# A change to a kernel

A Trainium2 kernel in raw Bass. Each change is traced through the code before it is run; then its result is given, and at the end why.

## The inputs

From the reference program:

~~~python
D_MODEL = 1024
BATCH = 1
SEQ = 256
DEPTH = 1
HEAD_DIM = 64
N_HEADS_FOX = 8
N_HEADS_MOBA = 8
FOX_WIDTH = N_HEADS_FOX * HEAD_DIM
MOBA_WIDTH = N_HEADS_MOBA * HEAD_DIM
MIX_WIDTH = FOX_WIDTH + MOBA_WIDTH
IN_WIDTH = 3 * FOX_WIDTH + 3 * MOBA_WIDTH + N_HEADS_FOX
Q_BLOCK = 128
MOBA_BLOCK = 256
MOBA_TOPK = 3
MOBA_Q_CHUNK = 64
NUM_BUCKETS = 32
MAX_DISTANCE = 128
N_EXPERTS = 32
TOP_K = 4
D_EXPERT = D_MODEL
SWIGLU_LIMIT = 7.0
SWIGLU_ALPHA = 1.702
EXPERT_ROW_BLOCK = 128
RMS_EPS = 1e-6
D_FF = 2816
F_GROUPS = 4
F_GROUP_CH = 128
F_WIDTH = F_GROUPS * F_GROUP_CH
DA_HEADS = 4
DA_HEAD_DIM = 64
DA_V_DIM = 2 * DA_HEAD_DIM
QK_WIDTH = DA_HEADS * 2 * DA_HEAD_DIM
V_WIDTH = DA_HEADS * DA_V_DIM
GATE_WIDTH = 2 * D_MODEL
IN_WIDTH_2 = F_WIDTH + 2 * QK_WIDTH + V_WIDTH + GATE_WIDTH
REL_BUCKETS = 32
REL_MAX_DIST = 128
NORM_EPS = 1e-6
SUBLN_EPS = 1e-5
_drawn_inputs = setup_inputs
def setup_inputs(seed=0):
    out = dict(first_inputs(seed))
    for name, value in second_inputs(seed + 1).items():
        if name != "x":
            out[name + "_2"] = value
    return out
def setup_inputs(seed=0):
    import zlib
    import numpy as np
    out = dict(_drawn_inputs(seed))
    spreads = {}
    factors = {'g_post_ffn': 3.39,
     'b_router': 2.841,
     'b_gate_up': 8.0,
     'b_down': 8.0,
     'ffn1_norm_2': 6.884,
     'mix_norm_2': 4.402,
     'lambda_q2_2': 37.52,
     'lambda_k2_2': 200.0,
     'subln_g_2': 179.325,
     'ffn2_norm_2': 29.562,
     'final_norm_2': 22.516,
     'rel_bias_2': 7.101,
     'lambda_k1_2': 4.118}
    for name, (base, spread) in spreads.items():
        noise = np.random.default_rng([zlib.crc32(name.encode()), seed]).standard_normal(out[name].shape)
        drawn = base * np.exp(spread * noise) if base else spread * noise
        out[name] = jnp.asarray(drawn.astype(out[name].dtype))
    for name, factor in factors.items():
        out[name] = (out[name] * factor).astype(out[name].dtype)
    return out
~~~

## The kernel

This version passes the check below. Parts that the changes do not touch are left out, as marked.

~~~python
import math
from contextlib import ExitStack
import concourse.bass as bass
import numpy as np
from concourse import mybir
F32 = mybir.dt.float32
F32R = mybir.dt.float32r
I32 = mybir.dt.int32
U32 = mybir.dt.uint32
ALU = mybir.AluOpType
ACT = mybir.ActivationFunctionType
AX = mybir.AxisListType.X
P = 128
T = 256
TT = T // P
D = 1024
KT = D // P
HALF = 512
DH = 64
NHEAD = 16
NE = 32
TOPK = 4
CH = 32
NCH = T // CH
INL = 3
QUARTERS = P // CH
QC = D // QUARTERS
GR = P
NGR = T // GR
DFF = 2816
FT = DFF // P
NEG = -1.0e30
LAMBDA_INIT = 0.8 - 0.6 * math.exp(-0.3 * 0)
# ... lines 34 to 39 stand in the diff
CAUSAL_BUCKETS = [1, 2, 3, 4, 5, 6, 7, 8, 9, 10, 11, 12, 13, 14, 15, 16, 19, 21, 24, 27, 31, 35, 40, 46, 52,
                  59, 67, 77, 87, 99, 113]
C_ID, C_FLIP, C_MASK, C_TRI, C_OH, C_IOTA, C_END = 0, 128, 256, 384, 896, 1152, 1280
R_C, R_GPM, R_GPF, R_F1, R_MN, R_F2, R_ADA, R_SUB, R_END = 0, 8, 16, 24, 32, 40, 48, 96, 97
def tables():
    k = np.zeros((P, C_END), np.float32)
    i = np.arange(P)
    k[:, C_ID:C_ID + P] = i[:, None] == i[None, :]
    k[:, C_FLIP:C_FLIP + P] = i[:, None] == P - 1 - i[None, :]
    k[:, C_MASK:C_MASK + P] = np.where(i[None, :] > i[:, None], NEG, 0.0)
    t = np.arange(T)
    for tt in range(TT):
        k[:, C_TRI + tt * T:C_TRI + (tt + 1) * T] = (tt * P + i)[:, None] <= t[None, :]
    bucket = np.searchsorted(CAUSAL_BUCKETS, T - 1 - t, side="right")
    k[:NE, C_OH:C_OH + T] = np.arange(NE)[:, None] == bucket[None, :]
    k[:, C_IOTA:C_IOTA + P] = i
    f = np.zeros((P, 5 * T), np.float32)
    for st in range(TT):
        a = 2 * np.pi * ((st * P + i)[:, None] * t[None, :] % T) / T
        f[:, st * 2 * T:st * 2 * T + T] = np.cos(a)
        f[:, st * 2 * T + T:(st + 1) * 2 * T] = np.sin(a)
    b = 2 * np.pi * (i[:, None] * i[None, :] % P) / P
    f[:, 4 * T:4 * T + P] = np.cos(b) / math.sqrt(T * P)
    f[:, 4 * T + P:5 * T] = -np.sin(b) / math.sqrt(T * P)
    return k, f
def two_blocks(nc, a, const1, const2, out):
    with ExitStack() as ctx:
        def sb(name, cols, parts=P, dt=F32):
            return ctx.enter_context(nc.sbuf_tensor(name, [parts, cols], dt))
        def last_address(cols):
            return nc.sbuf_base - 4 * cols
        def part(name, address, off, cols):
            return nc.alloc_sbuf_tensor_at(name, [P, cols], F32R, offset=address + 4 * off)
        sems = {}
        def sem(name):
            if name not in sems:
                sems[name] = ctx.enter_context(nc.semaphore(name))
            return sems[name]
        PS = ctx.enter_context(nc.psum_tensor("PS", [P, 8, HALF], F32))
        ring = sb("ring", SLOTS * SLAB)
        ring_at = last_address(SLOTS * SLAB)
        X = sb("X", TT * D)[:, :].rearrange("p (t d) -> p t d", t=TT)
        XNf = sb("XN", TT * D)
        xn_at = last_address(TT * D)
        XN = XNf[:, :].rearrange("p (t d) -> p t d", t=TT)
        ARENA_COLS = 16512
        rows_and_arena = sb("arena", KT * T + ARENA_COLS)
        ht_at = last_address(KT * T + ARENA_COLS)
        arena_at = ht_at + 4 * KT * T
        HTf, arena = rows_and_arena[:, 0:KT * T], rows_and_arena[:, KT * T:KT * T + ARENA_COLS]
        HT = HTf.rearrange("p (k t) -> p k t", k=KT)
        K1 = sb("ident", P)
        IOTA = sb("iota", P)
        ONES = sb("ones", P)
        VALS = sb("vals", 32 * 4)
        VC = sb("veccols", 104)
        AB = sb("adacols", 32)
        ST = sb("stats", 96)
        COND = sb("cond", 8)
        CNT = ctx.enter_context(nc.sbuf_tensor("counts", [1, NE + 3], I32))
        gate_dram = nc.dram_tensor("gate_rows", (2, D), F32, kind="Internal").ap()
        toeplitz_dram = nc.dram_tensor("toeplitz_rows", (8, 384), F32, kind="Internal").ap()
        def area(off, *shape, parts=P):
            n = int(np.prod(shape))
            assert off + n <= ARENA_COLS
            v = arena[0:parts, off:off + n]
            if len(shape) == 2:
                v = v.rearrange("p (a b) -> p a b", a=shape[0])
            elif len(shape) == 3:
                v = v.rearrange("p (a b c) -> p a b c", a=shape[0], b=shape[1])
            return v
        ident = K1[:, :]
        ones = ONES[:, :]
        BIAS2 = area(0, 4, TT, T)
        GGF = area(2048, D)
        GGM = area(3072, D)
        SCORE_BANKS = ((0, 1), (5, 6))
        ADA_BANK = (6, 6, 7, 7, 7, 7)
        TOEP = area(0, 8, T)
        QT = [area(4096, 4, T), area(6144, 4, T)]
        KTT = [area(5120, 4, T), area(7168, 4, T)]
        V = [area(8192, TT, HALF), area(9216, TT, HALF)]
# ... lines 122 to 146 left out
        YS = [area(14808 + HALF * c, HALF) for c in range(INL)]
        BGU_RAW = area(7168, HALF)
        BGU_PARTS = [part(f"bgu_{n}", arena_at, 7680 + HALF * j, HALF)[:, :] for j, n in enumerate(("high", "low"))]
# ... lines 150 to 171 left out
        SQUARES = area(10496, 2, HALF)
# ... lines 173 to 193 left out
        QT2, KT2, V2 = area(8192, 4, T), area(9216, 4, T), area(10240, TT, HALF)
# ... lines 195 to 204 left out
        MG = area(3072, HALF)
# ... lines 206 to 267 left out
        def piece_views(p):
            slab, kind, k0, n0 = pieces[p]
            nk, n = (KT, P) if kind == "T" else (2, HALF)
# ... lines 271 to 274 left out
        def unit(kind, slab, n0, eng, op, dst, tt=0, gate_tile=None, gate=0, guard=0):
# ... lines 276 to 303 left out
        q_units(WIN[0], HALF, KTT[0], "copy")
        v_units(WIN[1], 0, V[0])
        q_units(WIN[1], HALF, QT[1], "scale")
        q_units(WIN[2], 0, KTT[1], "copy")
        v_units(WIN[2], HALF, V[1])
# ... lines 309 to 311 left out
        wo1_pieces = [piece(WOUT, "tok", k, h * HALF) for k in range(0, KT, 2) for h in range(2)]
        wo1_done = len(pieces)
        down_pieces = []
        def ffn_units(base):
# ... lines 316 to 323 left out
            down_pieces.append([[piece(base + 6 + j, "tok", k, h * HALF) for k in range(0, min(KT, FT - j * KT), 2)
# ... lines 325 to 329 left out
        q_units(WIN2, HALF, QT2, "scale")
        q_units(WIN2 + 1, 0, KT2, "copy")
        v_units(WIN2 + 1, HALF, V2)
# ... lines 333 to 340 left out
        wo_pieces = [piece(WOUT2, "tok", k, h * HALF) for k in range(0, KT, 2) for h in range(2)]
# ... lines 342 to 348 left out
        for p, (slab, *_) in enumerate(pieces):
# ... lines 350 to 408 left out
        def _(sp):
# ... lines 410 to 431 left out
            def load(g):
# ... lines 433 to 443 left out
                if g == WIN[0]:
                    sp.dma_start(dst[:, :, 0:HALF], src[:, :, 0:HALF]).then_inc(sem("win_half"), 16)
                    dst, src = dst[:, :, HALF:D], src[:, :, HALF:D]
# ... lines 447 to 490 left out
        def _(pool):
# ... lines 492 to 550 left out
        def _(act):
# ... lines 552 to 570 left out
            def split_until(p):
                while split[0] <= p:
# ... lines 573 to 579 left out
                    w, high, _ = piece_views(q)
# ... lines 581 to 588 left out
            def copy_units(u0, u1):
                waiting = None
                for u in units[u0:u1]:
# ... lines 592 to 604 left out
                    src = PS[:, u["i"] % 4, 0:(T if u["kind"] == "T" else HALF)]
# ... lines 606 to 684 left out
            for p in range(NHEAD // 2 + 1):
# ... lines 686 to 689 left out
                if p < NHEAD // 2:
# ... lines 691 to 695 left out
                    for qt in range(TT):
                        keys = slice(P * qt, P * (2 * qt + 1))
                        for n, bank in enumerate(SCORE_BANKS[b]):
                            c = slice(2 * qt + n, 2 * qt + n + 1)
                            ins = f(PR[b][:, n, keys], PS[:, bank, keys], ACT.Exp, bias=m[:, c], accum_out=total_of[:, c])
# ... lines 701 to 724 left out
            for h in range(2):
                act.wait_ge(sem("htok_mm"), 3 + h)
                f(XN[:, 1, h * HALF:(h + 1) * HALF], PS[:, 2 + h, :]).then_inc(sem("htok_A"), 1)
# ... lines 728 to 742 left out
                act.wait_ge(sem("expert_down_mm"), n)
                f(YS[c % INL], PS[:, DOWN_BANK[c % INL], :]).then_inc(sem("y_A"), 1)
            with act.Fori(0, NE // ACT_TURN) as i:
                for q in range(ACT_TURN):
                    e = i * ACT_TURN + q
                    n = load_count(act, e)
                    chunks(act, n, e, gate, [sem("sig")])
                    chunks(act, n, e, selections(q % 2), [sem("sgt_sb")])
                    chunks(act, n, e, result, [sem("y_A")])
            with crowded(act):
                to_spare(act, ("sig", "sgt_sb", "y_A"))
                with act.Fori(0, NE) as e:
                    for c in range(INL, NCH):
                        gate(spare(e, c), c)
                        selections(0)(spare(e, c), c)
                        result(spare(e, c), c)
                act.wait_ge(sem("combined"), spare(NE - 1, NCH - 1))
            load_root()
            act.wait_ge(sem("combined"), done(NE))
            post_norm_and_norm(1, 2, VC[:, R_F1:R_F1 + 8], None)
            copy_units(m1[0], m2[0])
            split_until(down_done[0] - 1)
            load_root()
            norm(3, VC[:, R_MN:R_MN + 8], None)
            copy_units(m2[0], mv[0])
            act.wait_ge(sem("lam_dots"), 1)
            f(ST[0:1, 76:78], ST[0:1, 74:76], ACT.Exp).then_inc(sem("lam_exp"), 1)
            for g in range(4):
                act.wait_ge(sem("four_mm"), g + 1)
                f(YT[:, g, :], PS[:, 6 + g % 2, 0:T]).then_inc(sem("four_sb"), 1)
            split_until(PIECESV + 2)
            for t in range(8 + 2):
                if 2 <= t < 10:
                    s = t - 2
                    act.wait_ge(sem("diff_turned"), s + 1)
                    if s >= 2:
                        act.wait_ge(sem("diff_mixed"), s - 1)
                    f(PT2[:, s % 2, :], PS[:, 6 + s % 2, 0:T]).then_inc(sem("diff_turned_sb"), 1)
                if t < 8:
                    b = t % 3
                    act.wait_ge(sem("diff_max"), t + 1)
                    if t >= 3:
                        act.wait_ge(sem("diff_turned"), t - 2)
                    if t == 0:
                        act.wait_ge(sem("four_sb"), 4)
                        act.wait_ge(sem("four_mm"), 4)
                    for c in range(2):
                        ins = f(PD[b][:, c, :], PS[:, DIFF_BANKS[t % 2][c], 0:T], ACT.Exp,
                                bias=ST[:, 16 + 2 * b + c:17 + 2 * b + c],
                                accum_out=ST[:, 22 + 2 * b + c:23 + 2 * b + c])
                    ins.then_inc(sem("diff_exp"), 1)
            load_root()
            act.wait_ge(sem("diff_mixed"), 8)
            for s in range(8):
                f(area(11264 + s * P, P), PS[:, 4 + s // 4, (s % 4) * P:(s % 4 + 1) * P], ACT.Square,
                  accum_out=ST[:, 40 + s:41 + s]).then_inc(sem("sub_sums"), 1)
            act.wait_ge(sem("sub_scales"), 1)
            f(ST[:, 56:64], ST[:, 48:56], ACT.Sqrt).then_inc(sem("sub_sums"), 1)
            copy_units(mv[0], HALF_GATES)
            act.wait_ge(sem("sub_turned"), 2)
            f(OT[:, 2:4, :], PS[:, 7, :].rearrange("p (h t) -> p h t", h=2), scale=ST[:, 73:74]).then_inc(sem("sub_sb"), 1)
            copy_units(HALF_GATES, m3[0])
            for j in range(KT):
                act.wait_ge(sem("merged"), j + 1)
                f(MH[:, j, :], MSUM[j % 2]).then_inc(sem("merged_high"), 1)
            split_until(wo_done - 1)
            load_root()
            norm(4, VC[:, R_F2:R_F2 + 8], None)
            copy_units(m3[0], m4[0])
            split_until(len(pieces) - 1)
            load_root()
            norm(5, None, None)
        @block.tensor
        def _(pe):
            mm = nc.tensor.matmul
            def three(out_, lhs, rhs, first, last, **kw):
                mm(out_, lhs[0], rhs[0], start=first, stop=False, **kw)
                mm(out_, lhs[0], rhs[1], start=False, stop=False, **kw)
                return mm(out_, lhs[1], rhs[0], start=False, stop=last, **kw)
            def pair(bank, high, low, k, first, last):
# ... lines 823 to 828 stand in the diff
                for k in range(2):
                    ins = three(PS[:, bank, :], [x[:, kt0 + k, t0] for x in parts], (high[:, k, :], low[:, k, :]),
                                first and k == 0, last and k == 1, skip_group_check=True)
                return ins
            def tok_piece(p, parts, kt0, bank_of, first, last):
                pe.wait_ge(sem("split_low"), p + 1)
                for tt in range(TT):
                    ins = tok_rows(p, tt, parts, kt0, bank_of(tt), first, last)
                ins.then_inc(sem("piece_mm"), 1)
            def sum_rows(todo, parts, last_kt):
                for p, kt0, h in todo[:-4]:
                    tok_piece(p, parts, kt0, lambda tt: 4 + 2 * tt + h, kt0 == 0, kt0 == last_kt)
                for tt in range(TT):
                    for p, kt0, h in todo[-4:]:
                        if tt == 0:
                            pe.wait_ge(sem("split_low"), p + 1)
                        ins = tok_rows(p, tt, parts, kt0, 4 + 2 * tt + h, kt0 == 0, kt0 == last_kt)
                        if tt == 1:
                            ins.then_inc(sem("piece_mm"), 1)
                    if tt == 0:
                        ins.then_inc(sem("first_rows_mm"), 1)
            def unit_products(u0, u1, x, fresh=None):
                for u in units[u0:u1]:
                    new = fresh is not None and u["i"] - u0 < (1 if u["kind"] == "T" else 2)
                    if u["i"] >= 4:
                        prev = units[u["i"] - 4]
                        pe.wait_ge(sem("unit_" + prev["eng"]), prev["ordinal"])
                    if u["kind"] == "T":
                        p = u["pieces"][0]
                        pe.wait_ge(sem("split_low"), p + 1)
                        _, high, low = piece_views(p)
                        for k in range(KT):
                            if new:
                                pe.wait_ge(sem("ht_low"), KT * (fresh - 2) + max(k + 1, 2))
                            if u["op"] in SUMMED:
                                ins = pair(u["i"] % 4, high[:, k, :], low[:, k, :], k, k == 0, k == KT - 1)
                            else:
                                ins = three(PS[:, u["i"] % 4, 0:T], (high[:, k, :], low[:, k, :]), [part[:, k, :] for part in x],
                                            k == 0, k == KT - 1)
                        ins.then_inc(sem("piece_mm"), 1)
                    elif u["tt"] == 1:
                        for n, p in enumerate(u["pieces"]):
                            if new:
                                pe.wait_ge(sem("ht_low"), KT * (fresh - 2) + max(2 * n + 2, 4))
# ... lines 873 to 878 stand in the diff
                        ins = nc.tensor.transpose(PS[:, kt // 2, o:o + P], XN[:, tt, kt * P:(kt + 1) * P], ident)
                        if tt == 1 and kt % 2:
                            ins.then_inc(sem("norm_turned"), 1)
# ... lines 882 to 887 stand in the diff
            def ada_rows(part):
                slab_wait(pe, ADA[part])
                if part:
                    pe.wait_ge(sem("ada_row"), part)
                bank = ADA_BANK[part]
                w = slab_view(ADA[part])
                wide = part in (2, 5)
                mixed = w.rearrange("p k (j t i) -> p k j t i", j=KT, t=QUARTERS)
                for k in range(KT):
                    for t in range(QUARTERS):
                        dst = PS[CH * t:CH * (t + 1), bank, 0:QC]
                        ins = mm(dst if wide else dst.rearrange("p (j i) -> p j i", j=KT), COND[:, k:k + 1].to_broadcast([P, CH]),
                                 w[:, k, t * QC:(t + 1) * QC] if wide else mixed[:, k, :, t, :], start=k == 0, stop=k == KT - 1)
                ins.then_inc(sem("ada_rows_mm"), 1)
            pe.wait_ge(sem("vec_in"), 16 * 8)
            pe.wait_ge(sem("k_in"), 16)
            nc.tensor.transpose(PS[:, 7, 0:R_END], VROWS, ident[0:R_END, 0:R_END]).then_inc(sem("opening_mm"), 1)
            pe.wait_ge(sem("oh_in"), 32)
            mm(PS[0:8, 5, 0:T], RB1, OH, start=True, stop=True).then_inc(sem("opening_mm"), 1)
            pe.wait_ge(sem("opening_D"), 3)
# ... lines 908 to 913 stand in the diff
                for k in range(KT):
                    t = k % QUARTERS
                    ins = mm(PS[CH * t:CH * (t + 1), bank, 0:T], w[:, k, :], HT[:, k, :], start=k < QUARTERS, stop=k >= QUARTERS)
# ... lines 917 to 922 stand in the diff
            pe.wait_ge(sem("opening_D"), 2)
            for tt in range(TT):
                ins = mm(PS[:, 7, tt * 8:tt * 8 + 8], FPART[:, tt * P:(tt + 1) * P], FOUR_ID[:, 0:8], start=True, stop=True)
            ins.then_inc(sem("forget_mm"), 1)
            unit_products(m0[0] + 4, FORGET_SUM, (HTH1, HTL))
            pe.wait_ge(sem("forget_log"), 1)
            pe.wait_ge(sem("tri_in"), 32)
            for tt in range(TT):
                ins = mm(PS[0:8, 7, 0:T], FEX[:, 1, tt * 8:tt * 8 + 8], TRI[:, tt, :], start=tt == 0, stop=tt == 1)
            ins.then_inc(sem("forget_mm"), 1)
            unit_products(FORGET_SUM, m1[0], (HTH1, HTL))
            pe.wait_ge(sem("att_ready"), 2)
            pe.wait_ge(sem("unit_A"), m1[1])
            pe.wait_ge(sem("unit_D"), m1[2])
            pe.wait_ge(sem("mask_in"), 32)
            pe.wait_ge(sem("att_ready"), 1)
            def scores(p):
                kind, j, banks = p // 4, p % 4, SCORE_BANKS[p % 2]
                if p >= 2:
                    pe.wait_ge(sem("att_exp"), p - 1)
                if p == 4:
                    pe.wait_ge(sem("toep_in"), 16)
                for qt in range(TT):
                    keys = P * (qt + 1)
                    into = [PS[:, b, P * qt:P * qt + keys] for b in banks]
                    for n in range(2):
                        o = slice(DH * n, DH * (n + 1))
                        mm(into[n], QT[kind][o, j, qt * P:(qt + 1) * P], KTT[kind][o, j, 0:keys], start=True, stop=False)
                    for n in range(2):
                        h = 2 * p + n
                        if kind == 0:
                            for half in CUM_PARTS:
                                mm(into[n], ID_R[:, h:h + 1].to_broadcast([P, P]), half[:, 0:keys], start=False, stop=False)
                            ins = mm(into[n][:, qt * P:keys], ID_R, MASK_R, start=False, stop=True)
                        else:
                            ins = mm(into[n], FLIP, TOEP[:, h - 8, T - keys:T], start=False, stop=True)
                ins.then_inc(sem("att_mm"), 1)
            def mix(p):
                pe.wait_ge(sem("att_turned_sb"), p + 1)
                if MIX_BANK[p] == 4 and p:
                    pe.wait_ge(sem("mix_low"), p)
                kind, col = p // 4, (p % 4) * 2 * DH
                for seg, (kt, to, first, last) in enumerate(((0, slice(0, P), True, True), (0, slice(P, T), True, False),
                                                             (1, slice(P, T), False, True))):
                    for n in range(2):
                        ins = mm(PS[DH * n:DH * (n + 1), MIX_BANK[p], to], V[kind][:, kt, col + DH * n:col + DH * (n + 1)],
                                 PRT[:, n, seg * P:(seg + 1) * P], start=first, stop=last)
                ins.then_inc(sem("att_mixed"), 1)
            def turn_pair(p):
                pe.wait_ge(sem("att_norm"), p + 1)
                if p:
                    pe.wait_ge(sem("att_turned_sb"), p)
                for n in range(2):
                    for c in range(3):
                        ins = nc.tensor.transpose(PS[:, 2 + n, c * P:(c + 1) * P], PR[p % 2][:, n, c * P:(c + 1) * P], ident)
                ins.then_inc(sem("att_turned"), 1)
            pairs = NHEAD // 2
            parts_at = {1: 2, 3: 3, 5: 4, 8: 5}
            for p in range(pairs + 1):
                if p < pairs:
                    scores(p)
                if p in parts_at:
                    ada_rows(parts_at[p])
                if p >= 2:
                    mix(p - 2)
                if p >= 1:
                    turn_pair(p - 1)
            todo = [(p, n // 2 * 2, n % 2) for n, p in enumerate(wo1_pieces)]
            pe.wait_ge(sem("mix_low"), pairs - 2)
            pe.wait_ge(sem("att_exp"), pairs)
            pe.wait_ge(sem("ada_row"), 6)
            for p, kt0, h in todo[:-4]:
                tok_piece(p, (MIXH, HTH), kt0, lambda tt: 4 + 2 * tt + h, kt0 == 0, False)
            mix(pairs - 1)
            for tt in range(TT):
                for p, kt0, h in todo[-4:]:
                    if tt == 0:
                        pe.wait_ge(sem("split_low"), p + 1)
                        pe.wait_ge(sem("mix_low"), kt0 + 2)
                    ins = tok_rows(p, tt, (MIXH, HTH), kt0, 4 + 2 * tt + h, False, kt0 == KT - 2)
                    if tt == 1:
                        ins.then_inc(sem("piece_mm"), 1)
                if tt == 0:
                    ins.then_inc(sem("first_rows_mm"), 1)
            turn_norm(1)
            pe.wait_ge(sem("router_in"), 32)
            for k in range(KT):
                t = k % QUARTERS
                pe.wait_ge(sem("ht_A" if k % 4 >= 2 else "ht_D"), 4 + k // 4 * 2 + k % 2 + 1)
                ins = mm(PS[CH * t:CH * (t + 1), 4, 0:T], WR[:, k, :], HT[:, k, :], start=k < QUARTERS, stop=k >= QUARTERS)
            ins.then_inc(sem("router_part_mm"), 1)
            def tokens(tt, h):
                for k in range(4):
                    ins = nc.tensor.transpose(PS[:, 2 * tt + h, k * P:(k + 1) * P], HT[:, 4 * h + k, tt * P:(tt + 1) * P], ident)
                ins.then_inc(sem("htok_mm"), 1)
            tokens(0, 0)
            pe.wait_ge(sem("router_part"), 1)
            for tt in range(TT):
                ins = mm(PS[:, 6 + tt, 0:NE], RPART[:, tt * P:(tt + 1) * P], FOUR_ID, start=True, stop=True)
# ... lines 1022 to 1027 stand in the diff
            mm(PS[:, 5, NE:2 * NE], TRI[:, 1, P:T], MK[:, 1, :], start=False, stop=True)
            mm(PS[0:1, 5, 2 * NE:3 * NE], ones[:, 0:1], MK[:, 0, :], start=True, stop=False)
            mm(PS[0:1, 5, 2 * NE:3 * NE], ones[:, 0:1], MK[:, 1, :], start=False, stop=True).then_inc(sem("rank_mm"), 1)
            tokens(1, 1)
            pe.wait_ge(sem("gates_made"), 1)
            for tt in range(TT):
                for t in range(QUARTERS):
                    ins = mm(PS[CH * t:CH * (t + 1), 6, tt * P:(tt + 1) * P], GT[:, tt, 0:NE], ident, start=True, stop=True)
            ins.then_inc(sem("gates_mm"), 1)
            for s in ("xt_mm", "first_quarter_mm", "first_half_mm", "third_quarter_mm", "gate_up_mm", "sgt_mm", "half_down_mm",
                      "expert_down_mm", "combined"):
                pe.sem_inc(sem(s), 1)
            pe.wait_ge(sem("htok_A"), 2)
            pe.wait_ge(sem("htok_D"), 2)
            def gather(n, c):
                o = CH * (c % INL)
                for tt in range(TT):
                    for t in range(QUARTERS):
                        ins = mm(PS[CH * t:CH * (t + 1), ROW_BANK[c % INL], 0:QC], SEL[:, tt, o:o + CH],
                                 XN[:, tt, t * QC:(t + 1) * QC], start=tt == 0, stop=tt == 1)
                ins.then_inc(sem("xt_mm"), 1)
            def half_products(ready, places, half, b, c, esel, quarter):
                if half == 0:
                    for n, rows_ in enumerate(BGU_PARTS):
                        mm(PS[:, c % INL, :], esel.rearrange("p t i -> p (t i)"), rows_, start=n == 0, stop=False,
                           skip_group_check=True)
                for k in range(KT // 2):
                    if k == KT // 4:
                        ins.then_inc(sem(quarter), 1)
                    if k % 2 == 0 and c == 0:
                        ready(k // 2)
                    w = gate_up_view(places[k // 2])
                    for t in range(QUARTERS):
                        q = slice(t * QC, (t + 1) * QC)
                        ins = mm(PS[CH * t:CH * (t + 1), c % INL, :].rearrange("p (u n) -> p u n", u=2),
                                 XTE[b][c % INL][:, KT // 2 * half + k, :], w[:, k % 2, :, q],
                                 start=False, stop=half == 1 and k == KT // 2 - 1, skip_group_check=True)
                return ins
            def parts_of(e, j):
                return lambda m: part_wait(pe, 6 * e + j + m), [part_use(6 * e + j + m)[0] for m in range(2)]
            def first_half(of, b, esel):
                def body(n, c):
                    pe.wait_ge(sem("xt_sb"), n)
                    if c >= 2:
                        pe.wait_ge(sem("y_A"), n - 1 - c)
                    half_products(*of, 0, b, c, esel, "first_quarter_mm").then_inc(sem("first_half_mm"), 1)
                return body
            def second_half(of, b):
                def body(n, c):
                    half_products(*of, 1, b, c, None, "third_quarter_mm").then_inc(sem("gate_up_mm"), 1)
                return body
            def selections(b):
                def body(n, c):
                    pe.wait_ge(sem("sel_gates"), n)
                    if c:
                        pe.wait_ge(sem("up_clip"), n - 1)
                    for tt in range(TT):
                        ins = nc.tensor.transpose(PS[:, ROW_BANK[c % INL], tt * P:(tt + 1) * P], SG[b][c % INL][:, tt, :], ident)
                    ins.then_inc(sem("sgt_mm"), 1)
                return body
            def gather_next(n, c):
                pe.wait_ge(sem("sgt_sb"), n - INL)
                if c:
                    pe.wait_ge(sem("up_clip"), n - INL - 1)
                gather(n, c)
            def down(of):
                ready, places = of
                def body(n, c):
                    pe.wait_ge(sem("hid"), n)
                    if c == 1:
                        pe.wait_ge(sem("xt_sb"), n + INL - 1)
                    elif c >= 2:
                        pe.wait_ge(sem("y_A"), n - 2)
                    for k in range(0, KT, 2):
                        if k == KT // 2:
                            ins.then_inc(sem("half_down_mm"), 1)
                        if k % 4 == 0 and c == 0:
                            ready(k // 4)
                        w = down_view(places[k // 4])
                        for h in range(2):
                            for j in range(2):
                                g = 2 * h + j
                                ins = mm(PS[CH * g:CH * (g + 1), DOWN_BANK[c % INL], :], HID[c % INL][:, k + j, :],
                                         w[:, k % 4 + j, h * HALF:(h + 1) * HALF], start=k == 0, stop=k == KT - 2)
                    ins.then_inc(sem("expert_down_mm"), 1)
                return body
            def combine(b):
                def body(n, c):
                    for tt in range(TT):
                        for h in range(2):
                            r = slice(2 * CH * h, 2 * CH * (h + 1))
                            ins = mm(total(tt, h), SGT[b][c % INL][r, tt * P:(tt + 1) * P], YS[c % INL][r, :],
                                     start=False, stop=False, skip_group_check=True)
# ... lines 1121 to 1126 left out
            chunks(pe, n, 0, gather, [sem("xt_mm")])
# ... lines 1128 to 1130 left out
            for tt in range(TT):
                for h in range(2):
                    r = slice(CH * (2 * tt + h), CH * (2 * tt + h + 1))
                    ins = mm(total(tt, h), GTT[r, tt * P:(tt + 1) * P], BDN[r, h * HALF:(h + 1) * HALF],
                             start=True, stop=False, skip_group_check=True)
# ... lines 1136 to 1145 left out
                pe.wait_ge(sem("xt_sb"), done(e))
                pe.wait_ge(sem("sgt_sb"), before(e))
                chunks(pe, n, e, first_half(parts_of(e, 0), b, ESEL[b]), [sem("first_quarter_mm"), sem("first_half_mm")])
                chunks(pe, n, e, second_half(parts_of(e, 2), b), [sem("third_quarter_mm"), sem("gate_up_mm")])
                if e < NE - 1:
                    n_after = load_count(pe, e + 2)
                pe.wait_ge(sem("y_A"), before(e))
                chunks(pe, n, e, selections(b), [sem("sgt_mm")])
                pe.wait_ge(sem("sel"), e + 3)
                chunks(pe, n_next, e + 1, gather_next, [sem("xt_mm")])
                if e == 0:
                    n_before = load_count(pe, -1)
                chunks(pe, n_before, e, combine(1 - b), [sem("combined")])
                pe.wait_ge(sem("up_clip"), done(e))
                chunks(pe, n, e, down(parts_of(e, 4)), [sem("half_down_mm"), sem("expert_down_mm")])
                n_before = n
            pe.wait_ge(sem("y_A"), before(NE))
            chunks(pe, n_before, NE, combine(1), [sem("combined")])
            with crowded(pe):
                to_spare(pe, ("first_half_mm", "gate_up_mm", "sgt_mm", "expert_down_mm"))
                here = [(lambda m: None, [2 * j, 2 * j + 1]) for j in range(3)]
                with pe.Fori(0, NE) as e:
                    pe.wait_ge(sem("spare_in"), e * 96 + 96)
                    pe.wait_ge(sem("esel"), e + NE + 2)
                    for c in range(INL, NCH):
                        n = spare(e, c)
                        pe.wait_ge(sem("sel"), spare_sel(e, c))
                        gather(n, c)
                        first_half(here[0], 0, ESEL[0])(n, c)
                        second_half(here[1], 0)(n, c)
                        selections(0)(n, c)
                        down(here[2])(n, c)
                        pe.wait_ge(sem("sgt_sb"), n)
                        pe.wait_ge(sem("y_A"), n)
                        combine(0)(n, c)
            def down_products(b):
                for j, slab_pieces in enumerate(down_pieces[b]):
                    pe.wait_ge(sem("hid_low"), FT * b + min(FT, KT * (j + 1)))
                    todo = [(p, KT * j + n // 2 * 2, n % 2) for n, p in enumerate(slab_pieces)]
                    if j == 2:
                        sum_rows(todo, (HH, HL), FT - 2)
                        return
                    for p, kt0, h in todo:
                        tok_piece(p, (HH, HL), kt0, lambda tt: 4 + 2 * tt + h, kt0 == 0, False)
            norm(2)
            unit_products(m1[0], m2[0], (HTH, HTL), fresh=2)
            down_products(0)
            norm(3)
            unit_products(m2[0], mv[0], (HTH, HTL), fresh=3)
            pe.wait_ge(sem("four_in"), 32)
            pe.wait_ge(sem("unit_A"), mu[1])
            pe.wait_ge(sem("unit_D"), mu[2])
            for g in range(5):
                if g < 4:
                    if g >= 2:
                        pe.wait_ge(sem("four_pos_sb"), g - 1)
                    for st in range(TT):
                        ins = mm(PS[:, 4 + g % 2, :], U2[:, st, g * P:(g + 1) * P], CS[:, st, :], start=st == 0, stop=st == 1)
                    ins.then_inc(sem("four_pos_mm"), 1)
                if g >= 1:
                    h = g - 1
                    pe.wait_ge(sem("four_pos_sb"), h + 1)
                    if h >= 2:
                        pe.wait_ge(sem("four_sb"), h - 1)
                    for c in range(2):
                        ins = mm(PS[:, 6 + h % 2, 0:T], CC[:, c, :], GF[h % 2][:, c * T:(c + 1) * T], start=c == 0, stop=c == 1)
                    ins.then_inc(sem("four_mm"), 1)
            pe.wait_ge(sem("unit_A"), mv[1])
            pe.wait_ge(sem("unit_D"), mv[2])
            pe.wait_ge(sem("diff_ready"), 2)
            pe.wait_ge(sem("four_sb"), 4)
            mm(PS[:, 7, 0:1], ones[0:1, :], ST[0:1, 79:80], start=True, stop=True).then_inc(sem("lam_mm"), 1)
            def two_scores(t):
                h, qt, into = t // 2, t % 2, [PS[:, b, 0:T] for b in DIFF_BANKS[t % 2]]
                if t >= 2:
                    pe.wait_ge(sem("diff_exp"), t - 1)
                for c in range(2):
                    o = slice(DH * c, DH * (c + 1))
                    mm(into[c], QT2[o, h, qt * P:(qt + 1) * P], KT2[o, h, :], start=True, stop=False)
                for c in range(2):
                    for n, bias in enumerate(BIAS_PARTS):
                        ins = mm(into[c], ID_R2, bias[:, h, qt, :], start=False, stop=n == 1)
# ... lines 1228 to 1233 stand in the diff
                    s = t - 3
                    pe.wait_ge(sem("diff_turned_sb"), s + 1)
                    for kt in range(2):
                        ins = mm(PS[:, 4 + s % 2, (s // 2) * P:(s // 2 + 1) * P], PT2[:, s % 2, kt * P:(kt + 1) * P],
                                 V2[:, kt, (s // 2) * P:(s // 2 + 1) * P], start=kt == 0, stop=kt == 1)
                    ins.then_inc(sem("diff_mixed"), 1)
                if 2 <= t < 10:
                    s = t - 2
                    pe.wait_ge(sem("diff_norm"), s + 1)
                    if s >= 2:
                        pe.wait_ge(sem("diff_turned_sb"), s - 1)
                    for kt in range(2):
                        ins = nc.tensor.transpose(PS[:, 6 + s % 2, kt * P:(kt + 1) * P],
                                                  PD[s % 3][:, 0, kt * P:(kt + 1) * P], ident)
                    ins.then_inc(sem("diff_turned"), 1)
            pe.wait_ge(sem("diff_exp"), 8)
            unit_products(mv[0], HALF_GATES, (HTH, HTL))
            pe.wait_ge(sem("sub_scales"), 3)
            pe.wait_ge(sem("diff_turned_sb"), 8)
            for h in range(4):
                for tt in range(TT):
                    o = (h % 2) * T + tt * P
                    ins = nc.tensor.transpose(PS[:, 6 + h // 2, o:o + P], ON[:, tt, h, :], ident)
                if h % 2:
                    ins.then_inc(sem("sub_turned"), 1)
            unit_products(HALF_GATES, m3[0], (HTH, HTL))
            slab_wait(pe, WFA)
            slab_wait(pe, WFA + 1)
            pe.wait_ge(sem("sub_sb"), 1)
            pe.wait_ge(sem("sub_sb_D"), 1)
            for j in range(KT):
                if j >= 4:
                    pe.wait_ge(sem("merged"), j - 3)
                for br, src in enumerate((YT, OT)):
                    w = slab_view(WFA + br)
                    for k in range(4):
                        ins = mm(PS[:, 4 + j % 4, br * T:(br + 1) * T], w[:, k, j * P:(j + 1) * P], src[:, k, :],
                                 start=k == 0, stop=k == 3)
                ins.then_inc(sem("branches_mm"), 1)
            pe.wait_ge(sem("merged_low"), KT)
            sum_rows([(p, n // 2 * 2, n % 2) for n, p in enumerate(wo_pieces)], (MH, ML), KT - 2)
            norm(4)
            unit_products(m3[0], m4[0], (HTH, HTL), fresh=4)
            down_products(1)
        @block.vector
        def _(dve):
            v = nc.vector
            step = [0]
            def link(ins):
                step[0] += 1
                ins.then_inc(sem("dve_step"), 1)
                dve.wait_ge(sem("dve_step"), step[0])
            def stt(out_, in0, scalar, in1, op0, op1):
                return v.scalar_tensor_tensor(out=out_, in0=in0, scalar=scalar, in1=in1, op0=op0, op1=op1)
            split = [0]
            def split_until(p):
                while split[0] <= p:
                    q = split[0]
                    dve.wait_ge(sem("split_high"), q + 1)
                    if q >= 4:
                        dve.wait_ge(sem("piece_mm"), q - 3)
                    w, high, low = piece_views(q)
                    v.tensor_tensor(low, w, high, ALU.subtract).then_inc(sem("split_low"), 1)
                    split[0] += 1
            def hidden_low(tile, n):
                dve.wait_ge(sem("hid_high"), n + 1)
                v.tensor_tensor(HL[:, n % FT, :], tile, HH[:, n % FT, :], ALU.subtract).then_inc(sem("hid_low"), 1)
            def copy_units(u0, u1):
                waiting = None
                for u in units[u0:u1]:
                    if u["op"] != "mul" and waiting:
                        hidden_low(*waiting)
                        waiting = None
                    split_to, first = min(u["pieces"][-1] + 3, last_piece(u)), PS[:, u["i"] % 4, 0:T]
                    if u["op"] in SUMMED:
                        second = second_of(u)
                        dve.wait_ge(sem("unit_second"), u["second"])
                        if u["op"] == "mul":
                            link(v.tensor_tensor(second, first, second, ALU.add))
                            dve.wait_ge(sem("unit_curve"), u["gate"])
# ... lines 1314 to 1325 left out
                    src = PS[:, u["i"] % 4, 0:(T if u["kind"] == "T" else HALF)]
# ... lines 1327 to 1375 left out
            def post_norm_rows(k, gg, tt):
# ... lines 1377 to 1384 left out
                v.tensor_tensor(XN[:, tt, HALF:D], total(tt, 1), gg[:, HALF:D], ALU.mult).then_inc(sem("post_z"), 1)
                dve.wait_ge(sem("post_ssq"), n + 1)
                v.tensor_tensor(XN[:, tt, 0:HALF], total(tt, 0), gg[:, 0:HALF], ALU.mult).then_inc(sem("post_z"), 1)
# ... lines 1388 to 1394 left out
            def add_result(weight, n, whole, count):
                def add(tt):
# ... lines 1397 to 1400 left out
                    for h in range(2):
                        xs = X[:, tt, h * HALF:(h + 1) * HALF]
# ... lines 1403 to 1452 left out
            link(v.tensor_tensor(FOUR_ID, ident[:, 0:CH], ident[:, CH:2 * CH], ALU.add))
            link(v.tensor_tensor(FOUR_ID, FOUR_ID, ident[:, 2 * CH:3 * CH], ALU.add))
            v.tensor_tensor(FOUR_ID, FOUR_ID, ident[:, 3 * CH:4 * CH], ALU.add).then_inc(sem("opening_D"), 1)
# ... lines 1456 to 1470 left out
            v.tensor_copy(ID_R, ident)
# ... lines 1472 to 1520 left out
            link(v.tensor_copy(ROW_ID[:, :, 0:NE], ident.rearrange("p (t e) -> p t e", t=QUARTERS)))
# ... lines 1522 to 1559 left out
            def token_rows(h):
                dve.wait_ge(sem("htok_mm"), 1 + h)
                v.tensor_copy(XN[:, 0, h * HALF:(h + 1) * HALF], PS[:, h, :]).then_inc(sem("htok_D"), 1)
# ... lines 1563 to 1591 left out
                    dve.wait_ge(sem("xt_mm"), n)
                    v.transpose(XTE[b][c % INL], turned(PS[:, ROW_BANK[c % INL], 0:QC])).then_inc(sem("xt_sb"), 1)
# ... lines 1594 to 1619 left out
            chunks(dve, n, 0, spread(0), [sem("xt_sb")])
# ... lines 1621 to 1628 left out
                    dve.wait_ge(sem("xt_mm"), done(e))
# ... lines 1630 to 1632 left out
                    chunks(dve, n_next, e + 1, spread((q + 1) % 2), [sem("xt_sb")])
# ... lines 1634 to 1666 left out
            v.tensor_copy(ID_R2, ident).then_inc(sem("diff_ready"), 1)
# ... lines 1668 to 1757 left out
~~~

## The check

Each version is built for the chip and then run in the instruction-level simulator with its race detector on. The run must end, and the outputs must be finite and agree with the reference within bounds. A version can fail by a data race, a semaphore race, a deadlock, NaN or inf, wrong values, a read of memory that it has not written, or a refusal by the build. The simulator fills memory that was never written with NaN and refuses most reads of bytes that still belong to an earlier tile.

## Change 1, to the kernel above

~~~diff
--- before.py
+++ after.py
@@ -34,6 +34,8 @@
 SLOTS = 4
 SLAB = KT * D
 PARTS = 9
+KEEP_ROWS = {0: (0, 0), 1: (0, 16), 2: (33, 13), 3: (0, 10), 4: (0, 10)}
+KEEP_COLUMNS = {2: 4, 3: 7, 4: 5}
 PLACES = (0, 1, 2, 4, 5, 6, 7, 3, 8)
 DVE_TURN, ACT_TURN = 8, 8
 TWO_SIDED = [1, 2, 3, 4, 5, 6, 7, 8, 12, 16, 23, 32, 46, 64, 91]
@@ -823,6 +825,9 @@
                 mm(PS[:, bank, :].rearrange("p (a t) -> p a t", a=2), high, HT_PAIR[:, :, k, :], start=first, stop=False,
                    skip_group_check=True)
                 return mm(PS[:, bank, 0:T], low, HT_PAIR[:, 0, k, :], start=False, stop=last, skip_group_check=True)
+            def keep_on(n, bank):
+                for _ in range(n):
+                    mm(PS[:, bank, HALF - P:HALF], ident, ident, start=True, stop=True, skip_group_check=True)
             def tok_rows(p, tt, parts, kt0, bank, first, last):
                 _, high, low = piece_views(p)
                 t0 = slice(tt * P, (tt + 1) * P)
@@ -873,6 +878,7 @@
                             tok_piece(p, x, 2 * n, lambda tt: (u["i"] - 1 + tt) % 4, n == 0, n == 3)
             def turn_norm(k):
                 for tt in range(TT):
+                    keep_on(KEEP_ROWS[k][tt], 3)
                     pe.wait_ge(sem("xn"), TT * k + tt + 1)
                     for kt in range(KT):
                         o = (kt % 2) * T + tt * P
@@ -882,6 +888,7 @@
             def norm(k):
                 turn_norm(k)
                 if k >= 2:
+                    keep_on(KEEP_COLUMNS[k], 4)
                     return
                 pe.wait_ge(sem("ht_A"), 4 * (k + 1))
                 pe.wait_ge(sem("ht_D"), 4 * (k + 1))
@@ -908,6 +915,7 @@
             turn_norm(0)
             for part in range(2):
                 ada_rows(part)
+            keep_on(10, 4)
             pe.wait_ge(sem("ht_A"), 4)
             pe.wait_ge(sem("ht_D"), 4)
             def few_columns(bank, w):
@@ -917,6 +925,7 @@
                 return ins
             pe.wait_ge(sem("wf_in"), 32)
             few_columns(7, WF).then_inc(sem("f_part_mm"), 1)
+            keep_on(9, 4)
             pe.wait_ge(sem("ht1_low"), 2)
             unit_products(m0[0], m0[0] + 4, (HTH1, HTL))
             pe.wait_ge(sem("f_part"), 1)
@@ -1022,6 +1031,7 @@
             ins.then_inc(sem("router_mm"), 1)
             tokens(0, 1)
             tokens(1, 0)
+            keep_on(4, 4)
             pe.wait_ge(sem("chosen"), 1)
             mm(PS[:, 5, 0:NE], TRI[:, 0, 0:P], MK[:, 0, :], start=True, stop=True)
             mm(PS[:, 5, NE:2 * NE], TRI[:, 0, P:T], MK[:, 0, :], start=True, stop=False)
@@ -1228,6 +1238,8 @@
                 ins.then_inc(sem("diff_mm"), 1)
             pe.wait_ge(sem("diff_ready"), 1)
             for t in range(8 + 3):
+                if t == 2:
+                    keep_on(11, 5)
                 if t < 8:
                     two_scores(t)
                 if t >= 3:
~~~

### Trace

1. The diff, hunk by hunk.
- Two dicts of counts: `KEEP_ROWS` has keys 0 to 4, `KEEP_COLUMNS` has keys 2 to 4.
- `keep_on(n, bank)`: n products `ident` by `ident` into columns 384:512 of a bank, start and stop set, no semaphore.
- `turn_norm`: bank 3, before each `xn` wait.
- `norm`: bank 4, after the transposes, for k = 2, 3, 4.
- Opening: 10 into bank 4 after `ada_rows`, then 9 into bank 4 after `few_columns`.
- Router: 4 into bank 4 before the `chosen` wait.
- Differential attention: 11 into bank 5 at t = 2.

2. Operand legality. `ident` is `K1[:, :]`, 128 by 128 F32, and the output is 128 by 128 F32, 512 bytes inside one 2 KiB bank. The first PE use of `ident` follows `pe.wait_ge(sem("k_in"), 16)`, and every `keep_on` comes later. All calls use K = 128, so no new row tile arises. PE calls `turn_norm` for k 0 to 4 and `norm` for 2 to 4, so each key exists.

3. What can a start flag spoil? The Trainium skill's PSUM page says that it clears the written bits of the whole bank, not the data. An open accumulation in the chosen bank would lose its sum, and finished data outside 384:512 survives. Each place therefore needs no open group, no live data in 384:512, and no reader on another engine.

4. `turn_norm`, tt = 1, counts 16, 13, 10, 10 for k = 1 to 4. Row 0 has just written bank 3 with kt = 6 at 0:128 and kt = 7 at 256:384. Row 1 writes 128:256 and 384:512, the latter over the dummy product. Could a reader already be on row 0's part? `norm_turned` is incremented only under `if tt == 1 and kt % 2`, so the bank has not been announced. The cleared bits do not matter, because the transposes add nothing to each other.

5. `turn_norm(2)`, tt = 0: 33 products into bank 3 before `xn` reaches 5. This one moves a write ahead of the old wait. The expert phase holds gate-up sums in banks `c % INL` = 0 to 2 and totals in 4 to 7. The `ROW_BANK` and `DOWN_BANK` definitions are left out; bank 3 can be one of them. PE runs `pe.wait_ge(sem("y_A"), before(NE))` before the last combine. That covers ACT's copies of down results, and ACT issues its `sgt_sb` copies before its `y_A` ones on a FIFO engine. DVE's gather reads are covered by `xt_sb` at `done(e)`. In the crowded loop PE waits `xt_sb`, `sgt_sb` and `y_A` for each spare chunk before combining. The post-norm then reads totals, which lie in other banks. No reader of bank 3 is left.

6. `norm` columns into bank 4: 4, 7 and 5 products. Bank 4 is `total(0, 0)`. It is read for row 0's post-norm or residual, whose result feeds XN. PE has passed `xn` >= 2k+2, after both rows. For k = 2 the printed post-norm lines multiply `total(tt, 0)` after `post_ssq`; the rest is left out, but the normalised row depends on these values. Next writers: `down_products` with `kt0 == 0` as first for k = 2 and 4, and the Fourier products with `start=st == 0` for k = 3. Neither builds on old data.

7. Opening. PE has so far written banks 7 and 5, 0 to 3 (transposes), and 6 (`ADA_BANK` for parts 0 and 1). Bank 4 is untouched. The `few_columns(7, WF)` result is in bank 7, so the second call leaves its reader alone. Later writes to bank 4 in `mix` and the output projection open with start.

8. Router. Bank 4 held the router partials in 0:T. Does ACT still read them? `pe.wait_ge(sem("router_part"), 1)` stands before the small products and before `keep_on(4, 4)`. The tokens use banks 0 to 3 and the router result banks 6 and 7. The totals start later with `start=True`, so no bias term is there to erase.

9. Differential attention at t = 2. Bank 5 last held Fourier g = 3. At g = 4, h = 3, PE waits `four_pos_sb` >= 4, so that copy is finished. Mixing writes `4 + s % 2` from s = 0 at t = 3; bank 5 is first written at t = 4, and its columns 384:512 only at s = 7, t = 10, with start. Turned blocks use 6 and 7. `DIFF_BANKS` is left out, but the mixed outputs fill all of 4 and 5 while scores keep running, which leaves 0 to 3 for scores. ACT's squares wait for `diff_mixed` >= 8.

10. Semaphores: no count changes, and finite extra PE work closes no cycle. No reader ever consumes a dummy value. The riskiest access is the bank 3 write ahead of `xn` in `turn_norm(2)`, closed by the `y_A` waits at the end of the expert phase. The forecast is a pass, with the left-out bank tables as the residual risk.

Verdict before the run: it passes the check (chance of passing: 94 in 100).

### Result

The version failed with a data race.

~~~text
PsumBankConflict: PSUM bank conflict (core 0): PE WRITE(PS) and the earlier DVE READ(PS) both use PSUM bank 3, partitions 0-31, and nothing orders them: the earlier instruction is DVE instruction #863 and engine PE is only synchronized with DVE instructions through #862.
Prior Instruction I-20058 : DVE StreamTranspose wait:S[xt_mm]>=R[DVE_tmp_20055] out=[dt.float32@arena_set:[[18560, 128], [1, 256]]] in=[dt.float32@PS_set+1536:[[4096, 128], [1, 8], [8, 32]]]  update:S[xt_sb]++1
Current Instruction I-14616 :  PE Matmult out=[dt.float32@PS_set+1920:[[4096, 128], [1, 128]]] in=[dt.float32@ident_set:[[128, 128], [1, 128]], dt.float32@ident_set:[[128, 128], [1, 128]]] start_tensor_calc=True stop_tensor_calc=True tile_size=(128, 128) tile_position=(0, 0) 
~~~

## Trying a fix

The message sets a PE write at PS+1920, bank 3 columns 384:512, the `keep_on` output, against DVE #863, a `StreamTranspose` reading PS+1536 that increments `xt_sb`: the `spread` body. PE is ordered only through #862. At e = NE - 1, PE still runs `chunks(pe, n_next, e + 1, gather_next, ...)`, and DVE answers with `spread` for index NE. No printed PE wait covers that answer: the loop stops at `xt_sb` >= `done(NE - 1)`, and `y_A` covers results of real experts. The likely reader is therefore this surplus turn; chunk control is left out. `KEEP_ROWS[2]` = (33, 13) moved a bank 3 write ahead of `xn` >= 5, which had hidden it. The repair needs PE to wait for `xt_sb` at `done(NE)`. One wait after the last combine covers every row bank and keeps all 33 products.

~~~diff
--- before.py
+++ after.py
@@ -1172,4 +1172,5 @@
             pe.wait_ge(sem("y_A"), before(NE))
             chunks(pe, n_before, NE, combine(1), [sem("combined")])
+            pe.wait_ge(sem("xt_sb"), done(NE))
             with crowded(pe):
                 to_spare(pe, ("first_half_mm", "gate_up_mm", "sgt_mm", "expert_down_mm"))
~~~

The wait takes in the increment of the surplus `spread`, so its read of bank 3 precedes the dummy products. DVE's answer needs only gathers that PE has already issued, so no cycle should arise; `combined` reaches `done(NE)` by the same chunk numbering. Later increments in the crowded loop come from DVE in order. The risks are a left-out count that never brings `xt_sb` to `done(NE)`, or another reader of a dummy bank hidden so far. Chance of passing: 83 in 100.

The patched version passed the check.

The run confirms that `xt_sb` reaches `done(NE)` and orders the read; the patched version was not run on a chip. The patch cures the fault by an order between the final spread and the dummy products, and it keeps all 33 of them. The try guessed at left-out chunk control. Its "No printed PE wait covers that answer" is too strong: `down` waits for `xt_sb` at `n + INL - 1` when its `c == 1` body runs.

## Why change 1 failed

The rule comes from the PSUM bank check: a PE write and a DVE read of one bank and partition range need an order. Before the change, the `xn` wait, which follows later DVE work, stood ahead of PE's bank 3 transposes. A chip can be harmed: the Trainium skill's PSUM page says that simultaneous accesses in one bank and quadrant raise `PSUM_COLLISION`, even at disjoint columns. The overlap itself was not run on a chip.

The trace in hindsight. Step 5 is where the trace failed. It named bank 3, the 33 products and the lost `xn` protection, then closed with "DVE's gather reads are covered by `xt_sb` at `done(e)`" and "No reader of bank 3 is left."

That assumed the last wait follows the last gather. The printed loop shows the reverse: the wait opens trip e, and `gather_next` for e + 1 comes later in the same trip. In `down`, only `c == 1` waits on `xt_sb`, at `n + INL - 1`. That covers the first look-ahead chunk alone, and only if that body runs. The patched version adds the wait that the loop lacks after its last trip.

Step 10 repeated the error by saying that the `y_A` waits close the access. Those waits concern ACT's copies of down results, so they do not by themselves order a DVE transpose.

To carry over. When writes are moved ahead of an old wait just after a loop that prefetches, run the last trip by hand and find, for the look-ahead item, a wait that comes after its reader. A wait at the head of each trip covers the prefetches up to the previous trip's, and never the one that the same trip issues later.
